# A change to a kernel

A Trainium2 kernel in Tile for eight cores. Each change is traced through the code before it is run; then its result is given, and at the end why.

## The inputs

From the reference program:

~~~python
D_MODEL = 1024
BATCH = 1
SEQ = 512
DEPTH = 2
CHUNK = 64
Q_BLOCK = 128
ROPE_THETA = 10000.0
LN_EPS = 1e-5
RMS_EPS = 1e-6
NEG_INF = -1e30
DEEPNORM_ALPHA = (2.0 * DEPTH) ** 0.25
DEEPNORM_BETA = (8.0 * DEPTH) ** -0.25
MLA_HEADS = 8
MLA_Q_RANK = 384
MLA_KV_RANK = 256
MLA_NOPE = 64
MLA_ROPE = 32
MLA_V = 64
REL_HEADS = 4
REL_DIM = 64
REL_BACK_CHUNKS = 8
MAX_REL_DIST = 256
REL_TABLE = (CHUNK - 1) + MAX_REL_DIST + 1
SWA_Q_HEADS = 4
SWA_KV_HEADS = 2
SWA_GROUP = SWA_Q_HEADS // SWA_KV_HEADS
SWA_DIM = 64
SWA_WINDOW = 128
SWA_BACK_CHUNKS = SWA_WINDOW // CHUNK
MIX_WIDTH = MLA_HEADS * MLA_V + REL_HEADS * REL_DIM + SWA_Q_HEADS * SWA_DIM
IN_SPLITS = [
    MLA_Q_RANK, MLA_KV_RANK, MLA_ROPE,
    REL_HEADS * REL_DIM, REL_HEADS * REL_DIM, REL_HEADS * REL_DIM,
    SWA_Q_HEADS * SWA_DIM, SWA_KV_HEADS * SWA_DIM, SWA_KV_HEADS * SWA_DIM,
]
IN_COLS = int(sum(IN_SPLITS))
IN_SPLIT_POINTS = [int(c) for c in np.cumsum(IN_SPLITS)[:-1]]
PEER_HEADS = 8
def setup_float32(seed: int = 0) -> dict:
    key = jax.random.key(0)
    ks = jax.random.split(key, 17)
    n = lambda k, shape: jax.random.normal(k, shape, dtype=jnp.float32)
    dk = MLA_NOPE + MLA_ROPE
    return {
        'x': n(ks[0], (BATCH, SEQ, D_MODEL)),
        'w_in': n(ks[1], (DEPTH, D_MODEL, IN_COLS)) * D_MODEL ** -0.5,
        'mla_q_norm': 1.0 + 0.01 * n(ks[2], (DEPTH, MLA_Q_RANK)),
        'mla_w_uq': n(ks[3], (DEPTH, MLA_Q_RANK, MLA_HEADS * dk)) * MLA_Q_RANK ** -0.5,
        'mla_kv_norm': 1.0 + 0.01 * n(ks[4], (DEPTH, MLA_KV_RANK)),
        'mla_w_ukv': n(ks[5], (DEPTH, MLA_KV_RANK, MLA_HEADS * (MLA_NOPE + MLA_V))) * MLA_KV_RANK ** -0.5,
        'rel_bias': 0.2 * n(ks[6], (DEPTH, REL_HEADS, REL_TABLE)),
        'swa_sinks': 0.5 * n(ks[7], (DEPTH, SWA_Q_HEADS)),
        'w_out': n(ks[8], (DEPTH, MIX_WIDTH, D_MODEL)) * (MIX_WIDTH ** -0.5 * DEEPNORM_BETA),
        'ln1_g': 1.0 + 0.01 * n(ks[9], (DEPTH, D_MODEL)),
        'ln1_b': 0.01 * n(ks[10], (DEPTH, D_MODEL)),
        'peer_wq': n(ks[11], (DEPTH, D_MODEL, PEER_HEADS * PEER_KEY_DIM)) * D_MODEL ** -0.5,
        'peer_keys': n(ks[12], (DEPTH, PEER_HEADS, 2, N_KEYS, PEER_KEY_DIM // 2)) * (PEER_KEY_DIM // 2) ** -0.5,
        'peer_u': n(ks[13], (DEPTH, N_EXPERTS, D_MODEL)) * D_MODEL ** -0.5,
        'peer_v': n(ks[14], (DEPTH, N_EXPERTS, D_MODEL)) * DEEPNORM_BETA,
        'ln2_g': 1.0 + 0.01 * n(ks[15], (DEPTH, D_MODEL)),
        'ln2_b': 0.01 * n(ks[16], (DEPTH, D_MODEL)),
    }
def setup_float32(seed=0):
    import zlib
    import numpy as np
    out = dict(_drawn_inputs(seed))
    spreads = {}
    factors = {'mla_q_norm': 7.369, 'mla_kv_norm': 6.796, 'swa_sinks': 44.267}
    for name, (base, spread) in spreads.items():
        noise = np.random.default_rng([zlib.crc32(name.encode()), seed]).standard_normal(out[name].shape)
        drawn = base * np.exp(spread * noise) if base else spread * noise
        out[name] = __import__('jax').numpy.asarray(drawn.astype(out[name].dtype))
    for name, factor in factors.items():
        out[name] = (out[name] * factor).astype(out[name].dtype)
    return out
def setup_inputs():
    return {k: jnp.asarray(v).astype(jnp.bfloat16) for k, v in setup_float32(0).items()}
~~~

## The kernel

This version passes the check below. Parts that the changes do not touch are left out, as marked.

~~~python
import ml_dtypes
import numpy as np
import concourse.bass as bass
import concourse.tile as tile
from concourse import mybir
from concourse.kernels.custom_comms.mesh import tile_mesh_alltoall_device, tile_mesh_allgather_device
F32 = mybir.dt.float32
F16 = mybir.dt.float16
BF16 = mybir.dt.bfloat16
I32 = mybir.dt.int32
AF = mybir.ActivationFunctionType
OP = mybir.AluOpType
AX = mybir.AxisListType.X
GROUPS = [list(range(8))]
ALPHA = 4.0 ** 0.25
NEG = -1e30
CORES = ("core_a", "core_b", "hbm")
def input_shard_spec():
    return {
        "x": (None, CORES, None),
        "rel_bias": (None, ("core_a", "core_b"), None),
        "swa_sinks": (None, ("core_a", "core_b")),
        "peer_u": (None, CORES, None),
        "peer_v": (None, CORES, None),
    }
def _tables():
    def rope(dim):
        inv = 10000.0 ** (-np.arange(0, dim, 2, dtype=np.float32) / dim)
        ang = np.arange(512, dtype=np.float32)[:, None] * inv[None, :].astype(np.float32)
        return np.cos(ang).astype(np.float32), np.sin(ang).astype(np.float32)
    c64, s64 = rope(64)
    c32, s32 = rope(32)
    tab = np.zeros((8, 128, 4, 64), np.float32)
# ... lines 34 to 58 left out
    ident = np.eye(128, dtype=np.float32)
    anti = ident[::-1].copy()
    slots = [(a, b) for a in range(16) for b in range(16 // (a + 1))]
    code = np.array([a * 16 + b for a, b in slots], np.int32)
    iconst = np.zeros((128, 128 + 200), np.int32)
    iconst[:, 0:128] = np.arange(128)
    iconst[:, 128:328] = np.tile(code, 4)
# ... lines 66 to 71 left out
def kernel(tc, ins, outs):
# ... lines 73 to 78 left out
    V, S, G, T = nc.vector, nc.scalar, nc.gpsimd, nc.tensor
    with (
        tc.tile_pool(name="sb", bufs=1) as sb,
        tc.tile_pool(name="psum", bufs=8, space=bass.MemoryType.PSUM) as psum,
        tc.tile_pool(name="dram", bufs=1, space=bass.MemoryType.DRAM) as dram,
    ):
        def ps(dtype=F32):
            if dtype == BF16:
                return psum.tile([128, 1024], BF16, tag="ps", name="psb")
            return psum.tile([128, 512], F32, tag="ps", name="psf")
        def sbt(shape, dtype, tag, bufs=None):
            return sb.tile(shape, dtype, tag=tag, name=tag, bufs=bufs)
# ... lines 91 to 102 left out
        ident = identf[:]
# ... lines 104 to 107 left out
        onesm = sbt([128, 128], F32, "onesm")
# ... lines 109 to 111 left out
        CG = ((0, 672), (1312, 1952), (672, 1312))
        def load_win(l, groups):
            if l not in w_in:
                w_in[l] = sbt([128, 8, 1952], BF16, "XU"[l])
            v = ins["w_in"][l].rearrange("(k p) n -> p k n", p=128)
            for c0, c1 in groups:
                for h in range(2):
                    eng = nc.scalar if h == 1 and l == 0 and c0 == 0 else nc.sync
                    eng.dma_start(w_in[l][:, 4 * h:4 * h + 4, c0:c1], v[:, 4 * h:4 * h + 4, c0:c1])
# ... lines 121 to 131 left out
        def put_vecs(tag):
            row, n, cols = vec_rows[tag]
            pv = ps(BF16)
            T.transpose(pv[:, 0:n], row[:], fcb[0:n, 0:n])
            V.tensor_copy(cols[:], pv[:, 0:n])
        load_vecs("vr", nc.scalar, (("mla_q_norm", 3), ("mla_kv_norm", 2)))
        load_win(0, CG[0:1])
        pc = sbt([128, 772], F32, "pc")
        nc.sync.dma_start(pc[:, 0:260], percore_d[bass.ds(pid, 1), :, 0:260].rearrange("o p f -> (o p) f"))
        tab = pc[:, 0:256].rearrange("p (a t) -> p a t", a=4)
        cmask = pc[:, 260:772]
        f_rel = pc[:, 256:257]
        f_swa = pc[:, 257:258]
        sinkadd = pc[:, 258:259]
        def vec(nm, l):
            tag, o, w = vec_off[nm]
            return vec_rows[tag][2][:, o + l * w:o + (l + 1) * w]
        sink_sb = sbt([128, 2], F32, "sink")
        sink_b = sbt([128, 2], BF16, "sinkb")
        hank = {}
        def load_bias(l):
            erow = erows[l]
            V.tensor_copy(erow[0:1, 0:64], erow[0:1, 64:65].to_broadcast([1, 64]))
            V.tensor_copy(erow[0:1, 384:640], erow[0:1, 383:384].to_broadcast([1, 256]))
            ed = dram.tile([1, 640], BF16, tag=f"ed{l}", name=f"ed{l}")
            nc.gpsimd.dma_start(ed[:], erow[:])
# ... lines 158 to 161 left out
            hank[l] = xh
        def bias_tile(l):
            pb = ps(BF16)
            for d in range(4):
                T.transpose(pb[:, (3 - d) * 128:(4 - d) * 128], hank[l][:, d, :], antib)
            b = sbt([128, 512], F32, f"bm{l}")
            V.scalar_tensor_tensor(b[:], pb[:, 0:512], f_rel, cmask, op0=OP.mult, op1=OP.add)
            return b
        def after(dst, src):
            G.tensor_copy(dst, src)
        def load_small(l, gate=None):
            pw = sbt([128, 8192], BF16, "PTG")
            uq = pw[:, 4096:6400].rearrange("p (k n) -> p k n", k=3)
            nc.sync.dma_start(uq, ins["mla_w_uq"][l].rearrange("(k p) n -> p k n", p=128))
            ukv = sbt([128, 2, 1024], BF16, "ukv")
            if l == 1:
                after(ukv[0:1, 0, 0:1], gate)
            nc.sync.dma_start(ukv[:], ins["mla_w_ukv"][l].rearrange("(k p) n -> p k n", p=128))
            small_w[l] = (uq, ukv, pw)
# ... lines 181 to 194 left out
        def perm_c(l):
            wp = small_w[l][2][:, 0:3328].rearrange("p (k n) -> p k n", k=8)
            for hf in range(2):
                for q, eng in ((0, V), (1, V), (2, V), (3, V if l == 0 else G)):
                    s6 = w_in[l][:, 2 * q:2 * q + 2, 1440:1824].rearrange("p k (h two f) -> p k h two f", two=2, f=32)
                    d6 = wp[:, 2 * q:2 * q + 2, 0:384].rearrange("p k (h two f) -> p k h two f", two=2, f=32)
                    eng.tensor_copy(d6[:, :, :, hf, :], s6[:, :, :, 1 - hf, :])
        def load_wout(l, gate):
            wo = sbt([128, 8, 1024], BF16, "Y")
            src = ins["w_out"][l]
            if l == 0:
                after(wo[:, 0:2, 0:1].rearrange("p c o -> p (c o)"), gate[:, 0:2])
            nc.sync.dma_start(wo[0:64, :, :], src[0:512, :].rearrange("(c p) n -> p c n", p=64))
            for t in range(2):
                o = 512 + 256 * t
                nc.sync.dma_start(wo[64:128, t::2, :], src[o:o + 256, :].rearrange("(c p) n -> p c n", p=64))
            return wo
        def load_wq(l, gate):
            wq = sbt([128, 8, 1024], BF16, "Y2")
            after(wq[0:1, 0, 0:1], gate)
            nc.sync.dma_start(wq[:], ins["peer_wq"][l].rearrange("(k p) n -> p k n", p=128))
            return wq
        def load_keys(l, gate):
            kr = sbt([128, 8, 128], BF16, "keyraw")
            after(kr[0:1, 0, 0:65:64], gate[:, 0:2])
            for p in range(2):
                nc.sync.dma_start(kr[:, :, p * 64:(p + 1) * 64], ins["peer_keys"][l, :, p, :, :].rearrange("h n d -> n h d"))
            kt = sbt([128, 8, 128], BF16, "keyT")
            pk = ps(BF16)
            for h in range(8):
                T.transpose(pk[:, h * 128:(h + 1) * 128], kr[:, h, :], identb)
            S.copy(kt[:].rearrange("p h n -> p (h n)"), pk[:])
            return kt
        uTs = {}
        big_raw = {}
        def uT_big(l, e0):
            t = sbt([128, 8, 1024], BF16, "Y2")
            for e in range(8):
                big_raw[l, e0 + e] = t[:, e, :]
            for q in range(2):
                if q == 1 and l == 0:
                    return lambda gate: (after(t[0:1, 4, 0:1], gate), nc.sync.dma_start(t[:, 4:8, :], ins["peer_u"][0, 512:1024, :].rearrange("(e p) n -> p e n", p=128)))
                r = (e0 + 4 * q) * 128
                nc.sync.dma_start(t[:, 4 * q:4 * q + 4, :], ins["peer_u"][l, r:r + 512, :].rearrange("(e p) n -> p e n", p=128))
        def uT_chunks(l, ets, engs, gate=None):
            if l > 1:
                return
            if l not in uTs:
                uTs[l] = sbt([128, 8, 2048], BF16, "UX"[l])
            for n, et in enumerate(ets):
                if (l, et) in big_raw:
                    ur = big_raw[l, et]
                else:
                    urt = sbt([128, 1024], BF16, "uraw", bufs=4)
                    if gate is not None:
                        after(urt[0:1, 0:1], gate)
                    nc.sync.dma_start(urt[:], ins["peer_u"][l, et * 128:(et + 1) * 128, :])
                    ur = urt[:]
                pu = ps(BF16)
                for dt in range(8):
                    T.transpose(pu[:, dt * 128:(dt + 1) * 128], ur[:, dt * 128:(dt + 1) * 128], identb)
                dst = uTs[l][:, :, et * 128:(et + 1) * 128]
                src = pu[:].rearrange("p (a b) -> p a b", a=8)
                if engs[n % len(engs)] == "v":
                    V.tensor_copy(dst, src)
                else:
                    S.copy(dst, src)
        def load_v(l, gate):
            vt = sbt([128, 16, 1024], BF16, "XU"[l])
            after(vt[0:1, 0:16:4, 0:1].rearrange("p c o -> p (c o)"), gate)
# ... lines 265 to 267 left out
        def rstd(y, v, tag, n):
            V.tensor_scalar(y[:].bitcast(I32), v[:].bitcast(I32), -0.5, float(0x5F1FFFF9), op0=OP.mult, op1=OP.add)
            t = sbt([128, n], F32, tag)
            c = -0.703952253
            for m in (2.38924456, 3.0 / c ** 2):
                V.tensor_tensor(t[:], y[:], y[:], op=OP.mult)
                V.tensor_tensor(t[:], t[:], v[:], op=OP.mult)
                V.scalar_tensor_tensor(y[:], t[:], -m, y[:], op0=OP.add, op1=OP.mult)
            return -0.5 * c ** 3
        def residual_norm(pieces, g, b):
            z = sbt([128, 8, 64], F32, "z")
            sq = sbt([128, 8, 64], F32, "t0")
            pm = ps()
            n = len(pieces)
            sts = []
            def stat(i):
                T.matmul(pm[:, 0:128], onesm[:], sts[i][:].rearrange("p a t -> p (a t)"), start=i == 0, stop=i == n - 1, skip_group_check=True)
            for i, (a0, a1, write) in enumerate(pieces):
                zi = z[:, a0:a1, :]
                write(zi)
                if i:
                    stat(i - 1)
                st = sbt([128, 2, 64], F32, "lnst", bufs=2)
                sts.append(st)
                S.activation(sq[:, a0:a1, :], zi, AF.Square)
                V.tensor_reduce(st[:, 0, :], zi.rearrange("p a t -> p t a"), axis=AX, op=OP.add)
                V.tensor_reduce(st[:, 1, :], sq[:, a0:a1, :].rearrange("p a t -> p t a"), axis=AX, op=OP.add)
            stat(n - 1)
            mean = sbt([128, 64], F32, "lnmean")
            V.tensor_scalar(mean[:], pm[:, 0:64], 1.0 / 1024, None, op0=OP.mult)
            m2 = sbt([128, 64], F32, "lnm2")
            V.tensor_tensor(m2[:], mean[:], mean[:], op=OP.mult)
            V.scalar_tensor_tensor(m2[:], pm[:, 64:128], 1.0 / 1024, m2[:], op0=OP.mult, op1=OP.subtract)
            r = sbt([128, 64], F32, "lnr")
            V.tensor_scalar(m2[:], m2[:], 1e-5, None, op0=OP.add)
            c = rstd(r, m2, "lnt", 64)
            for eng, a0, a1 in ((G, 5, 8), (V, 0, 5)):
                za = z[:, a0:a1, :]
                eng.tensor_tensor(za, za, mean[:].unsqueeze(1).to_broadcast([128, a1 - a0, 64]), op=OP.subtract)
                eng.tensor_tensor(za, za, g[:, a0:a1].unsqueeze(2).to_broadcast([128, a1 - a0, 64]), op=OP.mult)
            V.scalar_tensor_tensor(z[:], z[:], c, r[:].unsqueeze(1).to_broadcast([128, 8, 64]), op0=OP.mult, op1=OP.mult)
            return z
        def norm_out(z, b, x, X2):
            bb = b.unsqueeze(2).to_broadcast([128, 8, 64])
            V.tensor_tensor(X2[:, 0], z[:], bb, op=OP.add)
            V.tensor_tensor(x[:], z[:], bb, op=OP.add)
            V.tensor_tensor(X2[:, 1], x[:], X2[:, 0], op=OP.subtract)
# ... lines 315 to 329 left out
        big_rest = uT_big(0, 0)
        def warm(n, rhs):
            pw = ps()
            w = rhs.free_size()
            for _ in range(n):
                T.matmul(pw[:, 0:w], identh[:] if rhs.dtype == F16 else identb, rhs, start=True, stop=True)
        load_vecs("vl", nc.gpsimd, (("ln1_g", 8), ("ln1_b", 8), ("ln2_g", 8), ("ln2_b", 8)))
        warm(16, fcb[:, 0:384])
        Vs = sbt([128, 2, 4, 64], F32, "Vs")
# ... lines 339 to 343 left out
        for l in range(2):
            nhl = 1 if l == 0 else 2
            def xrhs(j, k):
                return xb[:, k, :] if l == 0 else X2[:, j, k, :]
# ... lines 348 to 356 left out
            ]
            def inproj(bk):
                plan = plans[bk]
                nj = nhl if bk == 0 else 1
                full = [p for p in plan if p[2] == 128]
                narrow = [p for p in plan if p[2] < 128]
                for part in (full, narrow):
                    for j in range(nj):
                        for k in range(8):
                            for i, (sl, base, m, which, c0) in enumerate(part):
                                lw = (w if which == "w" else wp)[:, k, c0:c0 + m]
                                T.matmul(pbv[bk][base:base + m, sl, :], lw, xrhs(j, k), start=k + i + j == 0 and part is full,
                                         stop=k == 7 and i == len(part) - 1 and j == nj - 1, skip_group_check=True)
            wp = perm_a(l)
            inproj(0)
            uqp = perm_q(l)
            if l == 0:
                put_vecs("vr")
            else:
                perm_c(l)
                inproj(2)
                uT_chunks(1, range(10, 12), "a")
            A = sbt([128, 8, 4, 64], F32, "Z1")
            G.memset(A[96:128, :, 0:2, :], 0.0)
            lg = sbt([128, 5, 64], F32, "hsq")
            sqt = sbt([128, 5, 64], F32, "sqt")
            S.activation(sqt[:], pbv[0][:, 0:5, :], AF.Square)
            V.tensor_tensor(lg[:, 0:3, :], pbv[0][:, 0:3, :], vec("mla_q_norm", l).unsqueeze(2).to_broadcast([128, 3, 64]), op=OP.mult)
            V.tensor_tensor(lg[:, 3:5, :], pbv[0][:, 3:5, :], vec("mla_kv_norm", l).unsqueeze(2).to_broadcast([128, 2, 64]), op=OP.mult)
            L2 = sbt([128, 2, 5, 64], F16, "lat2")
            S.copy(L2[:, 0], lg[:])
            V.tensor_tensor(L2[:, 1], lg[:], L2[:, 0], op=OP.subtract)
            krs = sbt([128, 2, 64], F32, "krs")
            V.tensor_tensor(krs[64:96], pbv[0][64:96, 5:7, :], tab[64:96, 2:4, :], op=OP.mult)
            pn = ps()
            for j in range(3):
                T.matmul(pn[:, 0:64], onesm[:], sqt[:, j, :], start=j == 0, stop=j == 2)
            for j in range(2):
                T.matmul(pn[:, 64:128], onesm[:], sqt[:, 3 + j, :], start=j == 0, stop=j == 1)
            ms = sbt([128, 2, 64], F32, "rms")
            V.tensor_scalar(ms[:, 0, :], pn[:, 0:64], 96.0 / 384, 96e-6, op0=OP.mult, op1=OP.add)
            V.tensor_scalar(ms[:, 1, :], pn[:, 64:128], 1.0 / 256, 1e-6, op0=OP.mult, op1=OP.add)
            rr = sbt([128, 2, 64], F32, "rr")
            c = rstd(rr[:].rearrange("p a t -> p (a t)"), ms[:].rearrange("p a t -> p (a t)"), "rmst", 128)
            V.tensor_scalar(rr[:], rr[:], c, None, op0=OP.mult)
            rq, rkv = rr[:, 0, :], rr[:, 1, :]
            pkv, pq, pqp = ps(), ps(), ps()
            pkv, pq, pqp = [p[:].rearrange("p (h t) -> p h t", h=8) for p in (pkv, pq, pqp)]
            if l == 1:
                inproj(1)
            for h in range(8):
                for j in range(2):
                    for k in range(3):
                        T.matmul(pqp[64:96, h, :], uqp[:, k, h, :], L2[:, j, k, :], start=k + j == 0, stop=k + j == 3)
            for h in range(8):
                for j in range(2):
                    for k in range(3):
                        T.matmul(pq[0:96, h, :], uq[:, k, h * 96:(h + 1) * 96], L2[:, j, k, :], start=k + j == 0, stop=k + j == 3)
            for h in range(8):
                for j in range(2):
                    for k in range(2):
                        T.matmul(pkv[:, h, :], ukv[:, k, h * 128:(h + 1) * 128], L2[:, j, 3 + k, :], start=k + j == 0, stop=k + j == 2)
            if l == 0:
                perm_c(0)
                inproj(2)
                inproj(1)
            else:
                uT_chunks(1, range(12, 14), "a")
            bc8 = lambda ap: ap.unsqueeze(1).to_broadcast([ap.shape[0], 8, 64])
            sw = sbt([128, 6, 64], F32, "sw")
            c2 = lambda a, n: tab[:, a, :].unsqueeze(1).to_broadcast([128, n, 64])
            V.tensor_tensor(sw[:, 0:2, :], pbv[2][:, 0:2, :], c2(0, 2), op=OP.mult)
            V.tensor_tensor(sw[:, 2:4, :], pbv[2][:, 2:4, :], c2(1, 2), op=OP.mult)
            V.tensor_tensor(sw[:, 4, :], pbv[2][:, 5, :], tab[:, 0, :], op=OP.mult)
            V.tensor_tensor(sw[:, 5, :], pbv[2][:, 4, :], tab[:, 1, :], op=OP.mult)
            for rh in range(2):
                rows = slice(64 * rh, 64 * rh + 64)
                G.tensor_tensor(A[0:64, 2 * rh + 1::4, 2, :], sw[rows, 0:2, :], sw[rows, 2:4, :], op=OP.add)
                V.tensor_tensor(A[0:64, 4 * rh + 1:4 * rh + 4:2, 3, :], sw[rows, 4:5, :].to_broadcast([64, 2, 64]), sw[rows, 5:6, :].to_broadcast([64, 2, 64]), op=OP.add)
            G.tensor_tensor(A[64:96, :, 1, :], bc8(krs[64:96, 0, :]), bc8(krs[64:96, 1, :]), op=OP.add)
            for rh in range(2):
                rows = slice(64 * rh, 64 * rh + 64)
                d0 = 2 * rh
                S.copy(A[64:128, 4 * rh + 1:4 * rh + 4:2, 3, :], pbv[2][rows, 6:7, :].to_broadcast([64, 2, 64]))
                S.copy(A[0:64, d0::4, 2, :], pbv[1][rows, 0:2, :])
                S.copy(A[0:64, d0::4, 3, :], pbv[1][rows, 2:4, :])
                S.copy(A[64:128, d0::4, 3, :], pbv[1][rows, 4:6, :])
            cq = sbt([128, 2, 64], F32, "cq")
            V.tensor_tensor(cq[64:96], tab[64:96, 2:4, :], rq[64:96, :].unsqueeze(1).to_broadcast([32, 2, 64]), op=OP.mult)
            tq = sbt([128, 8, 64], F32, "t0")
            tqp = sbt([128, 8, 64], F32, "t1")
            V.tensor_tensor(tqp[64:96], pqp[64:96], bc8(cq[64:96, 1, :]), op=OP.mult)
            V.tensor_tensor(A[0:64, :, 0, :], pq[0:64], bc8(rq[0:64]), op=OP.mult)
            V.tensor_tensor(tq[64:96], pq[64:96], bc8(cq[64:96, 0, :]), op=OP.mult)
            G.tensor_tensor(A[64:96, :, 0, :], tq[64:96], tqp[64:96], op=OP.add)
            V.tensor_tensor(A[0:64, :, 1, :], pkv[0:64], bc8(rkv[0:64]), op=OP.mult)
            V.tensor_tensor(A[64:128, :, 2, :], pkv[64:128], bc8(rkv[64:128]), op=OP.mult)
            R = sbt([128, 4, 8, 64], F32, "Z2")
            tile_mesh_alltoall_device(tc, R[:], A[:], "R p S s t -> S p s R t", replica_groups=GROUPS)
            Rf = R[:].rearrange("p s r t -> p s (r t)")
            if l == 0:
                G.tensor_scalar(sink_sb[:], sink_b[:], f_swa, sinkadd, op0=OP.mult, op1=OP.add)
            bmt = bias_tile(0) if l == 0 else bm1
            uT_chunks(l, range(0, 4) if l == 0 else range(14, 16), "av")
            if l == 0:
                big_rest(R[0:1, 0, 0, 0:1])
            wo = load_wout(l, R[:, 0, 0, :])
            if l == 1:
                wq = load_wq(1, R[0:1, 0, 0, 0:1])
            uT = uTs[l]
            warm(7 if l == 0 else 12, L2[:].rearrange("p a k t -> p (a k t)")[:, 0:512])
            PTt = sbt([128, 2, 4, 512], F32, "PTG")
            order = [(qt, s) for qt in (3, 2, 1, 0) for s in (1, 0)]
            sps = {}
            def qk(qt, s):
                Lk = 128 * (qt + 1)
                dk = 96 if s == 0 else 64
                qs, ks = (0, 1) if s == 0 else (2, 3)
                p1 = ps()
                tc.keep_in_program_order(T.matmul(p1[:, 0:Lk], Rf[0:dk, qs, qt * 128:(qt + 1) * 128], Rf[0:dk, ks, 0:Lk], start=True, stop=s == 1))
                if s == 0:
                    T.matmul(p1[:, Lk - 64:Lk], mrow[0:1, 0:128], mrow[0:1, 128:192], start=False, stop=True)
                sps[qt, s] = p1
            pin = tc.keep_in_program_order
            Yb = sbt([128, 8, 2, 64], F16, "Yb")
            Pn, nms, pts, pys = {}, {}, {}, {}
            def v_heads(s):
                pt = ps()
                for kt in range(4):
                    pin(T.transpose(pt[:, kt * 128:(kt + 1) * 128], Rf[:, 2 + s, kt * 128:(kt + 1) * 128], ident))
                pin(S.copy(Vs[:, s], pt[:].rearrange("p (k n) -> p k n", k=4)[:, :, 64:128]))
            def soft_max(it):
                qt, s = it
                Lk = 128 * (qt + 1)
                p1 = sps[it]
                P = Pn[it] = sbt([128, 512], F32, "P", bufs=4)
                nm = nms[it] = sbt([128, 4], F32, "nm", bufs=8)
                if s == 0:
                    src = p1
                    pin(V.tensor_reduce(nm[:, 0:1], p1[:, 0:Lk], axis=AX, op=OP.max, negate=True))
                else:
                    src = P
                    pin(V.scalar_tensor_tensor(P[:, 0:Lk], p1[:, 0:Lk], 0.125, bmt[:, 512 - Lk:512], op0=OP.mult, op1=OP.add))
                    pin(V.tensor_reduce(nm[:, 0:1], P[:, 0:Lk], axis=AX, op=OP.max))
                    pin(V.tensor_scalar(nm[:, 0:1], nm[:, 0:1], sink_sb[:, l:l + 1], -1.0, op0=OP.max, op1=OP.mult))
                if s == 1:
                    pin(S.activation(nm[:, 2:3], sink_sb[:, l:l + 1], AF.Exp, bias=nm[:, 0:1]))
                pin(S.activation(P[:, 0:Lk], src[:, 0:Lk], AF.Exp, bias=nm[:, 0:1], accum_out=nm[:, 1:2]))
            def normalise(it):
                qt, s = it
                Lk = 128 * (qt + 1)
                P, nm = Pn[it], nms[it]
                if s == 1:
                    pin(V.tensor_tensor(nm[:, 1:2], nm[:, 1:2], nm[:, 2:3], op=OP.add))
                pin(V.reciprocal(nm[:, 3:4], nm[:, 1:2]))
                pin(G.tensor_scalar(P[:, 0:Lk], P[:, 0:Lk], nm[:, 3:4], 1.0, op0=OP.mult, op1=OP.mult))
            def turn(it):
                qt, s = it
                pt = ps()
                for kt in range(qt + 1):
                    pin(T.transpose(pt[:, kt * 128:(kt + 1) * 128], Pn[it][:, kt * 128:(kt + 1) * 128], ident))
                pts[it] = pt
            def unload(it):
                qt, s = it
                dst = PTt[:, s, 0:qt + 1, qt * 128:(qt + 1) * 128]
                srcp = pts[it][:, 0:128 * (qt + 1)].rearrange("p (k n) -> p k n", n=128)
                pin(V.tensor_copy(dst, srcp) if s == 0 else S.copy(dst, srcp))
            def pv(it):
                qt, s = it
                if qt % 2:
                    pys[s] = ps()
                qc = slice(qt * 128, (qt + 1) * 128)
                for kt in range(qt + 1):
                    pin(T.matmul(pys[s][0:64, qc], Vs[:, s, kt, :], PTt[:, s, kt, qc], start=kt == 0, stop=kt == qt))
            def emit_y(it):
                qt, s = it
                if qt % 2 == 0:
                    rows = slice(64 * s, 64 * s + 64)
                    cs = slice(qt * 128, qt * 128 + 256)
                    rs = slice(2 * qt, 2 * qt + 4)
                    pyv = pys[s][0:64, cs].rearrange("p (r t) -> p r t", t=64)
                    pin(S.copy(Yb[rows, rs, 0, :], pyv))
                    pin(V.tensor_tensor(Yb[rows, rs, 1, :], pyv, Yb[rows, rs, 0, :], op=OP.subtract))
            qk(*order[0])
            for s in range(2):
                v_heads(s)
            for it in order[1:4]:
                qk(*it)
            for i in range(len(order) + 4):
                at = lambda d: order[i - d] if 0 <= i - d < len(order) else None
                if at(0):
                    soft_max(at(0))
                if at(1):
                    normalise(at(1))
                if at(2):
                    turn(at(2))
                if i >= 1 and i + 3 < len(order):
                    qk(*order[i + 3])
                if at(3):
                    unload(at(3))
                if at(3):
                    pv(at(3))
                if at(4):
                    emit_y(at(4))
                if l == 0 and i in (3, 5):
                    uT_chunks(0, [4 + i // 4], "a")
            keyT = load_keys(l, R[0:1, 0, 0, :])
            if l == 0:
                bm1 = bias_tile(1)
                put_vecs("vl")
            Yr = sbt([128, 8, 128], F16, "Yr")
            tile_mesh_alltoall_device(tc, Yr[:], Yb[:].rearrange("p r a t -> p r (a t)"), replica_groups=GROUPS)
            uT_chunks(l, range(6, 8) if l == 0 else [], "av")
            if l == 0:
                wq = load_wq(0, Yb[0:1, 0, 0, 0:1])
            warm(5, Yb[:].rearrange("p r a t -> p (r a t)")[:, 0:512])
            def mix_piece(a0, a1):
                def write(zi):
                    pm = ps()
                    for dt in range(a0, a1):
                        for c in range(8):
                            for j in range(2):
                                T.matmul(pm[:, (dt - a0) * 64:(dt - a0) * 64 + 64], wo[:, c, dt * 128:(dt + 1) * 128], Yr[:, c, j * 64:j * 64 + 64], start=c + j == 0, stop=c + j == 8)
                    V.scalar_tensor_tensor(zi, xT[:, a0:a1, :], ALPHA, pm[:, 0:(a1 - a0) * 64].rearrange("p (a t) -> p a t", t=64), op0=OP.mult, op1=OP.add)
                return (a0, a1, write)
            z = residual_norm([mix_piece(0, 5), mix_piece(5, 8)], vec("ln1_g", l), vec("ln1_b", l))
            x1 = sbt([128, 8, 64], F32, "x1")
            X2 = sbt([128, 2, 8, 64], F16, "X2")
            norm_out(z, vec("ln1_b", l), x1, X2)
            XA = sbt([128, 8, 8, 64], F16, "Z2")
            tile_mesh_allgather_device(tc, XA[:].rearrange("p r k t -> p r (k t)"), X2[:, 0].rearrange("p k t -> p (k t)"), "R p f -> S p R f", replica_groups=GROUPS)
            uT_chunks(l, range(8, 16) if l == 0 else [], "a", R[0:1, 0, 0, 0:1])
            if l == 1:
                warm(18, Yr[:].rearrange("p r f -> p (r f)")[:, 0:512])
            pqh = ps()
            for j in range(2):
                for h in range(8):
                    for k in range(8):
                        T.matmul(pqh[:, h * 64:h * 64 + 64], wq[:, k, h * 128:(h + 1) * 128], X2[:, j, k, :], start=j + h + k == 0, stop=j == 1 and h == 7 and k == 7, skip_group_check=True)
            vt = load_v(l, XA[0:1, 0, 0, 0:4])
            Q2 = sbt([128, 2, 8, 64], F16, "Q2")
            qv = pqh[:].rearrange("p (h t) -> p h t", h=8)
            S.copy(Q2[:, 0], qv)
            V.tensor_tensor(Q2[:, 1], qv, Q2[:, 0], op=OP.subtract)
            act = sbt([128, 16, 512], F16, "Y2")
            hid = {}
            def gemm1_part(et, part):
# ... lines 604 to 610 left out
            def gemm1(ets):
                for et in ets:
                    gemm1_part(et, 0)
                    gemm1_part(et, 1)
# ... lines 615 to 683 left out
            for tb in range(8):
# ... lines 685 to 704 left out
                if tb % 4 == 3:
                    tile_mesh_alltoall_device(tc, Gr[:, hf].rearrange("p r e t -> p r (e t)"), Gm[:, hf, :].rearrange("p (r f) -> p r f", r=8), replica_groups=GROUPS)
            gemm1(range(12, 16))
            for e0, e1 in ((0, 12), (12, 16)):
                for hf in range(2):
                    for et in range(e0, e1):
                        V.tensor_tensor(a5[:, et, hf], a5[:, et, hf], Gr[:, hf, :, et, :], op=OP.mult)
            if l == 0:
                w_in[1] = sbt([128, 8, 1952], BF16, "U")
                after(w_in[1][0:1, 0:8:4, 40:1952:640], Gr[0:1, 1, 0:2, 0, 0:3])
                load_win(1, CG)
                load_small(1, Gr[0:1, 1, 0, 0, 0:1])
            PIECES = ((0, 4), (4, 7), (7, 8))
            Ps = sbt([128, 4096], F16, "Z1")
            Pr = sbt([128, 4096], F16, "Z2")
            pf = None
            def evac(dt, bank, a0, a1):
                dst = Ps[:, a0 * 512:a1 * 512].rearrange("p (r k t) -> p r k t", r=8, t=64)[:, :, dt - a0, :]
                src = bank[:].rearrange("p (r t) -> p r t", r=8)
                if dt % 2 == 0:
                    S.copy(dst, src)
                else:
                    V.tensor_copy(dst, src)
            def send(a0, a1):
                o = slice(a0 * 512, a1 * 512)
                tile_mesh_alltoall_device(tc, Pr[:, o].rearrange("p (r f) -> p r f", r=8), Ps[:, o].rearrange("p (r f) -> p r f", r=8), replica_groups=GROUPS)
            def ffn_piece(a0, a1):
                def write(zi):
                    pf = ps()
                    w64 = (a1 - a0) * 64
                    for r in range(8):
                        T.matmul(pf[:, 0:w64], identh[:], Pr[:, a0 * 512 + r * w64:a0 * 512 + (r + 1) * w64], start=r == 0, stop=r == 7)
                    V.scalar_tensor_tensor(zi, x1[:, a0:a1, :], ALPHA, pf[:, 0:w64].rearrange("p (a t) -> p a t", t=64), op0=OP.mult, op1=OP.add)
                return (a0, a1, write)
# ... lines 739 to 745 left out
            for a0, a1 in PIECES[1:]:
                for dt in range(a0, a1):
                    pd = ps()
                    for et in range(16):
                        T.matmul(pd[:], vt[:, et, dt * 128:(dt + 1) * 128], act[:, et, :], start=et == 0, stop=et == 15)
                    evac(dt, pd, a0, a1)
                send(a0, a1)
            uT_chunks(l + 1, range(0, 4), "av")
            if l == 0:
                uT_big(1, 4)
            last = PIECES[-1][0] * 512
            z = residual_norm([ffn_piece(*p) for p in PIECES], vec("ln2_g", l), vec("ln2_b", l))
            uT_chunks(l + 1, range(4, 10), "a")
            warm(4 if l == 0 else 16, Pr[:, last:last + 512])
            if l == 0:
                xT = sbt([128, 8, 64], F32, "xT")
                X2 = sbt([128, 2, 8, 64], F16, "X2")
                norm_out(z, vec("ln2_b", l), xT, X2)
        xo = sbt([128, 8, 64], BF16, "xb")
        orow = sbt([64, 1024], BF16, "rows")
        oa = sbt([64, 2, 8, 512], BF16, "PTG")
        oall = [oa[:, hf] for hf in range(2)]
        ov = out[0].rearrange("(r t) d -> t r d", r=8)
        for hf in range(2):
            ds = slice(4 * hf, 4 * hf + 4)
            V.tensor_tensor(xo[:, ds, :], z[:, ds, :], vec("ln2_b", 1)[:, ds].unsqueeze(2).to_broadcast([128, 4, 64]), op=OP.add)
            po = ps(BF16)
            for j in range(4):
                T.transpose(po[0:64, j * 128:(j + 1) * 128], xo[:, 4 * hf + j, :], identb)
# ... lines 775 to 779 left out
~~~

## The check

Each version is built for the chip and then run in the instruction-level simulator with its race detector on. The run must end, and the outputs must be finite and agree with the reference within bounds. A version can fail by a data race, a semaphore race, a deadlock, NaN or inf, wrong values, a read of memory that it has not written, or a refusal by the build. The simulator fills memory that was never written with NaN and refuses most reads of bytes that still belong to an earlier tile. Tile gives a tile its slot at its first write; tiles of one tag take their slots in the order in which the code first writes them, while other ready work may be reordered; a deadlock over slots is found when the kernel is built.

## Change 1, to the kernel above

~~~diff
--- before.py
+++ after.py
@@ -146,6 +146,7 @@
         def vec(nm, l):
             tag, o, w = vec_off[nm]
             return vec_rows[tag][2][:, o + l * w:o + (l + 1) * w]
+        sinkadd_e = sbt([128, 1], F32, "sinke")
         sink_sb = sbt([128, 2], F32, "sink")
         sink_b = sbt([128, 2], BF16, "sinkb")
         hank = {}
@@ -228,14 +229,19 @@
         uTs = {}
         big_raw = {}
         def uT_big(l, e0):
-            t = sbt([128, 8, 1024], BF16, "Y2")
+            t = sbt([128, 8, 1024], BF16, "Y2" if l == 0 else "Y")
             for e in range(8):
                 big_raw[l, e0 + e] = t[:, e, :]
-            for q in range(2):
-                if q == 1 and l == 0:
-                    return lambda gate: (after(t[0:1, 4, 0:1], gate), nc.sync.dma_start(t[:, 4:8, :], ins["peer_u"][0, 512:1024, :].rearrange("(e p) n -> p e n", p=128)))
-                r = (e0 + 4 * q) * 128
-                nc.sync.dma_start(t[:, 4 * q:4 * q + 4, :], ins["peer_u"][l, r:r + 512, :].rearrange("(e p) n -> p e n", p=128))
+            def load(q0, q1):
+                nc.sync.dma_start(t[:, q0:q1, :], ins["peer_u"][l, (e0 + q0) * 128:(e0 + q1) * 128, :].rearrange("(e p) n -> p e n", p=128))
+            if l == 0:
+                load(0, 2)
+                def rest(gate):
+                    after(t[0:1, 2, 0:1], gate)
+                    load(2, 8)
+                return rest
+            load(0, 4)
+            load(4, 8)
         def uT_chunks(l, ets, engs, gate=None):
             if l > 1:
                 return
@@ -375,9 +381,12 @@
             else:
                 perm_c(l)
                 inproj(2)
-                uT_chunks(1, range(10, 12), "a")
-            A = sbt([128, 8, 4, 64], F32, "Z1")
-            G.memset(A[96:128, :, 0:2, :], 0.0)
+            A = sbt([128, 2, 8, 2, 64], F32, "Z1")
+            G.memset(A[64:128, 1, :, 1, :], 0.0)
+            R = sbt([128, 2, 2, 8, 64], F32, "Z2")
+            Rf = [R[:, g].rearrange("p s r t -> p s (r t)") for g in range(2)]
+            def exchange(g):
+                tile_mesh_alltoall_device(tc, R[:, g], A[:, g], "R p S s t -> S p s R t", replica_groups=GROUPS)
             lg = sbt([128, 5, 64], F32, "hsq")
             sqt = sbt([128, 5, 64], F32, "sqt")
             S.activation(sqt[:], pbv[0][:, 0:5, :], AF.Square)
@@ -389,10 +398,10 @@
             krs = sbt([128, 2, 64], F32, "krs")
             V.tensor_tensor(krs[64:96], pbv[0][64:96, 5:7, :], tab[64:96, 2:4, :], op=OP.mult)
             pn = ps()
-            for j in range(3):
-                T.matmul(pn[:, 0:64], onesm[:], sqt[:, j, :], start=j == 0, stop=j == 2)
-            for j in range(2):
-                T.matmul(pn[:, 64:128], onesm[:], sqt[:, 3 + j, :], start=j == 0, stop=j == 1)
+            sqs = sbt([128, 2, 64], F32, "rmsq")
+            V.tensor_reduce(sqs[:, 0, :], sqt[:, 0:3, :].rearrange("p a t -> p t a"), axis=AX, op=OP.add)
+            V.tensor_tensor(sqs[:, 1, :], sqt[:, 3, :], sqt[:, 4, :], op=OP.add)
+            T.matmul(pn[:, 0:128], onesm[:], sqs[:].rearrange("p a t -> p (a t)"), start=True, stop=True)
             ms = sbt([128, 2, 64], F32, "rms")
             V.tensor_scalar(ms[:, 0, :], pn[:, 0:64], 96.0 / 384, 96e-6, op0=OP.mult, op1=OP.add)
             V.tensor_scalar(ms[:, 1, :], pn[:, 64:128], 1.0 / 256, 1e-6, op0=OP.mult, op1=OP.add)
@@ -400,91 +409,105 @@
             c = rstd(rr[:].rearrange("p a t -> p (a t)"), ms[:].rearrange("p a t -> p (a t)"), "rmst", 128)
             V.tensor_scalar(rr[:], rr[:], c, None, op0=OP.mult)
             rq, rkv = rr[:, 0, :], rr[:, 1, :]
-            pkv, pq, pqp = ps(), ps(), ps()
-            pkv, pq, pqp = [p[:].rearrange("p (h t) -> p h t", h=8) for p in (pkv, pq, pqp)]
-            if l == 1:
-                inproj(1)
-            for h in range(8):
-                for j in range(2):
-                    for k in range(3):
-                        T.matmul(pqp[64:96, h, :], uqp[:, k, h, :], L2[:, j, k, :], start=k + j == 0, stop=k + j == 3)
-            for h in range(8):
-                for j in range(2):
-                    for k in range(3):
-                        T.matmul(pq[0:96, h, :], uq[:, k, h * 96:(h + 1) * 96], L2[:, j, k, :], start=k + j == 0, stop=k + j == 3)
-            for h in range(8):
-                for j in range(2):
-                    for k in range(2):
-                        T.matmul(pkv[:, h, :], ukv[:, k, h * 128:(h + 1) * 128], L2[:, j, 3 + k, :], start=k + j == 0, stop=k + j == 2)
-            if l == 0:
+            bc8 = lambda ap, n=8: ap.unsqueeze(1).to_broadcast([ap.shape[0], n, 64])
+            def latent_heads():
+                cq = sbt([128, 2, 64], F32, "cq")
+                V.tensor_tensor(cq[64:96], tab[64:96, 2:4, :], rq[64:96, :].unsqueeze(1).to_broadcast([32, 2, 64]), op=OP.mult)
+                pq, pqp = [ps()[:].rearrange("p (h t) -> p h t", h=8) for _ in range(2)]
+                pkv = [ps()[:, 0:256].rearrange("p (h t) -> p h t", h=4) for _ in range(2)]
+                for h in range(8):
+                    for j in range(2):
+                        for k in range(3):
+                            T.matmul(pqp[64:96, h, :], uqp[:, k, h, :], L2[:, j, k, :], start=k + j == 0, stop=k + j == 3)
+                for h in range(8):
+                    for j in range(2):
+                        for k in range(3):
+                            T.matmul(pq[0:96, h, :], uq[:, k, h * 96:(h + 1) * 96], L2[:, j, k, :], start=k + j == 0, stop=k + j == 3)
+                for h in range(8):
+                    for j in range(2):
+                        for k in range(2):
+                            T.matmul(pkv[h // 4][:, h % 4, :], ukv[:, k, h * 128:(h + 1) * 128], L2[:, j, 3 + k, :], start=k + j == 0, stop=k + j == 2)
+                tq = sbt([128, 8, 64], F32, "t0")
+                tqp = sbt([128, 8, 64], F32, "t1")
+                V.tensor_tensor(tqp[64:96], pqp[64:96], bc8(cq[64:96, 1, :]), op=OP.mult)
+                V.tensor_tensor(tq[64:96], pq[64:96], bc8(cq[64:96, 0, :]), op=OP.mult)
+                G.tensor_tensor(A[64:96, 0, :, 0, :], tq[64:96], tqp[64:96], op=OP.add)
+                V.tensor_tensor(A[0:64, 0, :, 0, :], pq[0:64], bc8(rq[0:64]), op=OP.mult)
+                for hf in range(2):
+                    hs = slice(4 * hf, 4 * hf + 4)
+                    V.tensor_tensor(A[0:64, 0, hs, 1, :], pkv[hf][0:64], bc8(rkv[0:64], 4), op=OP.mult)
+                    for sl in range(2):
+                        r0 = 64 + 32 * sl
+                        V.tensor_tensor(A[96:128, 0, hs, sl, :], pkv[hf][r0:r0 + 32], bc8(rkv[r0:r0 + 32], 4), op=OP.mult)
+                exchange(0)
+            def banded_heads():
+                sw = sbt([128, 6, 64], F32, "sw")
+                c2 = lambda a, n: tab[:, a, :].unsqueeze(1).to_broadcast([128, n, 64])
+                V.tensor_tensor(sw[:, 0:2, :], pbv[2][:, 0:2, :], c2(0, 2), op=OP.mult)
+                V.tensor_tensor(sw[:, 2:4, :], pbv[2][:, 2:4, :], c2(1, 2), op=OP.mult)
+                V.tensor_tensor(sw[:, 4, :], pbv[2][:, 5, :], tab[:, 0, :], op=OP.mult)
+                V.tensor_tensor(sw[:, 5, :], pbv[2][:, 4, :], tab[:, 1, :], op=OP.mult)
+                for rh in range(2):
+                    rows = slice(64 * rh, 64 * rh + 64)
+                    G.tensor_tensor(A[0:64, 1, 2 * rh + 1::4, 0, :], sw[rows, 0:2, :], sw[rows, 2:4, :], op=OP.add)
+                    V.tensor_tensor(A[0:64, 1, 4 * rh + 1:4 * rh + 4:2, 1, :], sw[rows, 4:5, :].to_broadcast([64, 2, 64]), sw[rows, 5:6, :].to_broadcast([64, 2, 64]), op=OP.add)
+                for rh in range(2):
+                    rows = slice(64 * rh, 64 * rh + 64)
+                    d0 = 2 * rh
+                    S.copy(A[64:128, 1, 4 * rh + 1:4 * rh + 4:2, 0, :], pbv[2][rows, 6:7, :].to_broadcast([64, 2, 64]))
+                    S.copy(A[0:64, 1, d0::4, 0, :], pbv[1][rows, 0:2, :])
+                    S.copy(A[0:64, 1, d0::4, 1, :], pbv[1][rows, 2:4, :])
+                    S.copy(A[64:128, 1, d0::4, 0, :], pbv[1][rows, 4:6, :])
+                exchange(1)
+            G.tensor_tensor(A[64:96, 0, :, 1, :], bc8(krs[64:96, 0, :]), bc8(krs[64:96, 1, :]), op=OP.add)
+            if l == 0:
+                latent_heads()
                 perm_c(0)
                 inproj(2)
                 inproj(1)
+                banded_heads()
             else:
-                uT_chunks(1, range(12, 14), "a")
-            bc8 = lambda ap: ap.unsqueeze(1).to_broadcast([ap.shape[0], 8, 64])
-            sw = sbt([128, 6, 64], F32, "sw")
-            c2 = lambda a, n: tab[:, a, :].unsqueeze(1).to_broadcast([128, n, 64])
-            V.tensor_tensor(sw[:, 0:2, :], pbv[2][:, 0:2, :], c2(0, 2), op=OP.mult)
-            V.tensor_tensor(sw[:, 2:4, :], pbv[2][:, 2:4, :], c2(1, 2), op=OP.mult)
-            V.tensor_tensor(sw[:, 4, :], pbv[2][:, 5, :], tab[:, 0, :], op=OP.mult)
-            V.tensor_tensor(sw[:, 5, :], pbv[2][:, 4, :], tab[:, 1, :], op=OP.mult)
-            for rh in range(2):
-                rows = slice(64 * rh, 64 * rh + 64)
-                G.tensor_tensor(A[0:64, 2 * rh + 1::4, 2, :], sw[rows, 0:2, :], sw[rows, 2:4, :], op=OP.add)
-                V.tensor_tensor(A[0:64, 4 * rh + 1:4 * rh + 4:2, 3, :], sw[rows, 4:5, :].to_broadcast([64, 2, 64]), sw[rows, 5:6, :].to_broadcast([64, 2, 64]), op=OP.add)
-            G.tensor_tensor(A[64:96, :, 1, :], bc8(krs[64:96, 0, :]), bc8(krs[64:96, 1, :]), op=OP.add)
-            for rh in range(2):
-                rows = slice(64 * rh, 64 * rh + 64)
-                d0 = 2 * rh
-                S.copy(A[64:128, 4 * rh + 1:4 * rh + 4:2, 3, :], pbv[2][rows, 6:7, :].to_broadcast([64, 2, 64]))
-                S.copy(A[0:64, d0::4, 2, :], pbv[1][rows, 0:2, :])
-                S.copy(A[0:64, d0::4, 3, :], pbv[1][rows, 2:4, :])
-                S.copy(A[64:128, d0::4, 3, :], pbv[1][rows, 4:6, :])
-            cq = sbt([128, 2, 64], F32, "cq")
-            V.tensor_tensor(cq[64:96], tab[64:96, 2:4, :], rq[64:96, :].unsqueeze(1).to_broadcast([32, 2, 64]), op=OP.mult)
-            tq = sbt([128, 8, 64], F32, "t0")
-            tqp = sbt([128, 8, 64], F32, "t1")
-            V.tensor_tensor(tqp[64:96], pqp[64:96], bc8(cq[64:96, 1, :]), op=OP.mult)
-            V.tensor_tensor(A[0:64, :, 0, :], pq[0:64], bc8(rq[0:64]), op=OP.mult)
-            V.tensor_tensor(tq[64:96], pq[64:96], bc8(cq[64:96, 0, :]), op=OP.mult)
-            G.tensor_tensor(A[64:96, :, 0, :], tq[64:96], tqp[64:96], op=OP.add)
-            V.tensor_tensor(A[0:64, :, 1, :], pkv[0:64], bc8(rkv[0:64]), op=OP.mult)
-            V.tensor_tensor(A[64:128, :, 2, :], pkv[64:128], bc8(rkv[64:128]), op=OP.mult)
-            R = sbt([128, 4, 8, 64], F32, "Z2")
-            tile_mesh_alltoall_device(tc, R[:], A[:], "R p S s t -> S p s R t", replica_groups=GROUPS)
-            Rf = R[:].rearrange("p s r t -> p s (r t)")
+                inproj(1)
+                banded_heads()
+                latent_heads()
+            last = R[0:1, 1 - l, 0, 0, 0:4]
+            tc.keep_in_program_order(S.activation(sinkadd_e[:], sinkadd, AF.Exp))
             if l == 0:
                 G.tensor_scalar(sink_sb[:], sink_b[:], f_swa, sinkadd, op0=OP.mult, op1=OP.add)
-            bmt = bias_tile(0) if l == 0 else bm1
-            uT_chunks(l, range(0, 4) if l == 0 else range(14, 16), "av")
-            if l == 0:
-                big_rest(R[0:1, 0, 0, 0:1])
-            wo = load_wout(l, R[:, 0, 0, :])
+            if l == 0:
+                uT_chunks(0, range(2), "av")
+                big_rest(last[:, 0:1])
+            wo = load_wout(l, R[:, 1 - l, 0, 0, 0:4])
             if l == 1:
-                wq = load_wq(1, R[0:1, 0, 0, 0:1])
+                wq = load_wq(1, last[:, 0:1])
             uT = uTs[l]
-            warm(7 if l == 0 else 12, L2[:].rearrange("p a k t -> p (a k t)")[:, 0:512])
+            if l == 0:
+                warm(7, L2[:].rearrange("p a k t -> p (a k t)")[:, 0:512])
             PTt = sbt([128, 2, 4, 512], F32, "PTG")
-            order = [(qt, s) for qt in (3, 2, 1, 0) for s in (1, 0)]
+            order = [(qt, s) for s in (l, 1 - l) for qt in (3, 2, 1, 0)]
             sps = {}
             def qk(qt, s):
                 Lk = 128 * (qt + 1)
                 dk = 96 if s == 0 else 64
-                qs, ks = (0, 1) if s == 0 else (2, 3)
                 p1 = ps()
-                tc.keep_in_program_order(T.matmul(p1[:, 0:Lk], Rf[0:dk, qs, qt * 128:(qt + 1) * 128], Rf[0:dk, ks, 0:Lk], start=True, stop=s == 1))
+                tc.keep_in_program_order(T.matmul(p1[:, 0:Lk], Rf[s][0:dk, 0, qt * 128:(qt + 1) * 128], Rf[s][0:dk, 1, 0:Lk], start=True, stop=s == 1))
                 if s == 0:
                     T.matmul(p1[:, Lk - 64:Lk], mrow[0:1, 0:128], mrow[0:1, 128:192], start=False, stop=True)
                 sps[qt, s] = p1
+            bmt = None if l == 0 else bm1
             pin = tc.keep_in_program_order
             Yb = sbt([128, 8, 2, 64], F16, "Yb")
-            Pn, nms, pts, pys = {}, {}, {}, {}
+            Pn, nms, pts, pys, vts = {}, {}, {}, {}, {}
             def v_heads(s):
                 pt = ps()
+                vts[s] = pt[:, 0:256].rearrange("p (k n) -> p k n", k=4)
                 for kt in range(4):
-                    pin(T.transpose(pt[:, kt * 128:(kt + 1) * 128], Rf[:, 2 + s, kt * 128:(kt + 1) * 128], ident))
-                pin(S.copy(Vs[:, s], pt[:].rearrange("p (k n) -> p k n", k=4)[:, :, 64:128]))
+                    cs = slice(kt * 128, (kt + 1) * 128)
+                    if s == 0:
+                        for sl in range(2):
+                            pin(T.transpose(vts[s][:, kt, 32 * sl:32 * sl + 32], Rf[0][96:128, sl, cs], ident[96:128, 96:128]))
+                    else:
+                        pin(T.transpose(vts[s][:, kt, :], Rf[1][64:128, 0, cs], ident[64:128, 64:128]))
             def soft_max(it):
                 qt, s = it
                 Lk = 128 * (qt + 1)
@@ -537,36 +560,39 @@
                     pyv = pys[s][0:64, cs].rearrange("p (r t) -> p r t", t=64)
                     pin(S.copy(Yb[rows, rs, 0, :], pyv))
                     pin(V.tensor_tensor(Yb[rows, rs, 1, :], pyv, Yb[rows, rs, 0, :], op=OP.subtract))
-            qk(*order[0])
-            for s in range(2):
-                v_heads(s)
-            for it in order[1:4]:
+            for it in order[:2]:
                 qk(*it)
+            v_heads(l)
             for i in range(len(order) + 4):
                 at = lambda d: order[i - d] if 0 <= i - d < len(order) else None
+                if i == 2 and l == 0:
+                    bmt = bias_tile(0)
                 if at(0):
                     soft_max(at(0))
+                if i in (1, 4):
+                    sv = l if i == 1 else 1 - l
+                    pin(S.copy(Vs[:, sv], vts[sv]))
                 if at(1):
                     normalise(at(1))
                 if at(2):
                     turn(at(2))
-                if i >= 1 and i + 3 < len(order):
-                    qk(*order[i + 3])
+                if i + 2 < len(order):
+                    qk(*order[i + 2])
+                if i == 3:
+                    v_heads(1 - l)
                 if at(3):
                     unload(at(3))
                 if at(3):
                     pv(at(3))
                 if at(4):
                     emit_y(at(4))
-                if l == 0 and i in (3, 5):
-                    uT_chunks(0, [4 + i // 4], "a")
-            keyT = load_keys(l, R[0:1, 0, 0, :])
+            keyT = load_keys(l, last)
             if l == 0:
                 bm1 = bias_tile(1)
                 put_vecs("vl")
             Yr = sbt([128, 8, 128], F16, "Yr")
             tile_mesh_alltoall_device(tc, Yr[:], Yb[:].rearrange("p r a t -> p r (a t)"), replica_groups=GROUPS)
-            uT_chunks(l, range(6, 8) if l == 0 else [], "av")
+            uT_chunks(l, range(2, 8) if l == 0 else range(12, 16), "av")
             if l == 0:
                 wq = load_wq(0, Yb[0:1, 0, 0, 0:1])
             warm(5, Yb[:].rearrange("p r a t -> p (r a t)")[:, 0:512])
@@ -585,7 +611,7 @@
             norm_out(z, vec("ln1_b", l), x1, X2)
             XA = sbt([128, 8, 8, 64], F16, "Z2")
             tile_mesh_allgather_device(tc, XA[:].rearrange("p r k t -> p r (k t)"), X2[:, 0].rearrange("p k t -> p (k t)"), "R p f -> S p R f", replica_groups=GROUPS)
-            uT_chunks(l, range(8, 16) if l == 0 else [], "a", R[0:1, 0, 0, 0:1])
+            uT_chunks(l, range(8, 16) if l == 0 else [], "a", R[0:1, 1, 0, 0, 0:1])
             if l == 1:
                 warm(18, Yr[:].rearrange("p r f -> p (r f)")[:, 0:512])
             pqh = ps()
@@ -714,6 +740,7 @@
                 after(w_in[1][0:1, 0:8:4, 40:1952:640], Gr[0:1, 1, 0:2, 0, 0:3])
                 load_win(1, CG)
                 load_small(1, Gr[0:1, 1, 0, 0, 0:1])
+                uT_big(1, 4)
             PIECES = ((0, 4), (4, 7), (7, 8))
             Ps = sbt([128, 4096], F16, "Z1")
             Pr = sbt([128, 4096], F16, "Z2")
@@ -751,11 +778,9 @@
                     evac(dt, pd, a0, a1)
                 send(a0, a1)
             uT_chunks(l + 1, range(0, 4), "av")
-            if l == 0:
-                uT_big(1, 4)
             last = PIECES[-1][0] * 512
             z = residual_norm([ffn_piece(*p) for p in PIECES], vec("ln2_g", l), vec("ln2_b", l))
-            uT_chunks(l + 1, range(4, 10), "a")
+            uT_chunks(l + 1, range(4, 12), "a")
             warm(4 if l == 0 else 16, Pr[:, last:last + 512])
             if l == 0:
                 xT = sbt([128, 8, 64], F32, "xT")
~~~

### Trace

**Step 1, hunks in diff order.**
- h1: `sinkadd_e`, a new [128,1] F32 tile, tag "sinke".
- h2: `uT_big` uses tag "Y2" for l=0 and "Y" for l=1. Layer 0 loads row blocks 0–1, then 2–7 behind a gate.
- h3: `uT_chunks(1, 10..11)` is removed here. A becomes [128,2,8,2,64] in Z1 and R [128,2,2,8,64] in Z2. `Rf` is a list, and `exchange(g)` is new.
- h4: the squares are summed into `sqs` (tag "rmsq"), then one matmul writes `pn[:, 0:128]`.
- h5: `latent_heads` and `banded_heads` fill A[:,0] and A[:,1]. Also here: an Exp into `sinkadd_e`, gates from `last`, a new `order`, `vts`, and a new `v_heads`.
- h6: the attention loop. Prefetch depth is 2, the Vs copies sit at i=1 and 4, `bias_tile(0)` at i=2, `v_heads(1-l)` at i=3. Chunk ranges move.
- h7–h9: the gate index on R, the place of `uT_big(1, 4)`, and the range 4..11.

**Step 2, `sinkadd_e`.** The activation reads `pc[:, 258:259]`, inside columns 0:260, which the DMA loads. The result is never read. The values come from `_tables`, which is left out.

**Step 3, `uT_big` and tag "Y".** Does any raw chunk outlive its slot? In layer 0, t serves et 0–7. Blocks 0–1 are read by `uT_chunks(0, range(2), "av")`, and 2–7 by `range(2, 8)`. The next Y2 tile, `wq` from `load_wq(0, ...)`, is first written after both in the code. In layer 1, t in "Y" serves et 4–11. All are read by `uT_chunks(l + 1, range(4, 12), "a")` at the end of layer 0, before `load_wout(1)` writes the next Y tile. An earlier Y tile, wo of layer 0, was last read in `mix_piece`. No cycle appears among these.

The gate shapes hold: `last` is [1,4], `last[:,0:1]` is [1,1], and `t[0:1, 2, 0:1]` is [1,1]. In `load_wout` the gate is [128,4] cut to two columns, against a [128,2] destination.

**Step 4, chunk coverage.** Layer 0 writes 0–1, 2–7 and 8–15. Layer 1 writes 0–3, 4–11 and 12–15. Each is complete before the gemm1 code, whose body is left out.

**Step 5, is all of A written before it is sent?**
- Group 1, slot 0, rows 0:64: `2 * rh + 1::4` gives heads 1,5 and 3,7; `d0::4` gives 0,4 and 2,6. That is all eight.
- Group 1, slot 0, rows 64:128: `4 * rh + 1:4 * rh + 4:2` gives 1,3,5,7, and `d0::4` gives the even heads.
- Group 1, slot 1: rows 0:64 get the same two sets, and rows 64:128 get the memset.
- Group 0: rows 0:64 come from pq and pkv. Rows 64:96 come from tq+tqp in slot 0 and krs in slot 1. Rows 96:128 of both slots come from `pkv[hf][r0:r0 + 32]`, r0 = 64 and 96.

The vector instructions that fill group 0 have one PSUM input and one SBUF input starting on the same partition. A is covered.

**Step 6, norm sums.** `sqs[:, 0]` sums j=0..2 and `sqs[:, 1]` sums j=3,4. One matmul with `onesm` gives the same two column groups that `ms` reads. Equal up to rounding.

**Step 7, `v_heads`.** For s=0 the input is `Rf[0][96:128, sl, cs]`, 32 rows at partition 96, with `ident[96:128, 96:128]`; the output is [128,32] at column 32·sl. For s=1 it is 64 rows at partition 64 with the matching identity block. Could row tiles collide in one bank? The Trainium skill's PSUM page warns of TensorE writes from different row tiles into one bank × quadrant. Within one `pt` every transpose uses the same row range, so that warning is not met. Slots 0 and 1 hold v dims 0–31 and 32–63, in the right column order. The copies at i=1 and i=4 precede the first `pv` of each s, at i=3 and i=7.

**Step 8, PSUM slots in the loop.** In code order, at worst two score banks, two `pts`, one `vts` and two `pys` are live, seven of eight. `pb` at i=2 is consumed at once. For l=0, `bmt` is assigned at i=2, and the first s=1 softmax is at i=4.

**Step 9, does the new `order` keep `pys` intact?** The order is now `[(qt, s) for s in (l, 1 - l) for qt in (3, 2, 1, 0)]`. For l=0 it reads (3,0), (2,0), (1,0), (0,0), (3,1), (2,1), (1,1), (0,1). `pv` has `if qt % 2: pys[s] = ps()`. `emit_y` acts at even qt and reads `pys[s][0:64, cs]`. In the loop body `pv(at(3))` stands before `emit_y(at(4))`. By hand for l=0:
- i=3: pv(3,0) makes bank B0 and writes columns 384:512.
- i=4: pv(2,0) writes B0 columns 256:384. emit_y(3,0) does nothing, since qt is odd.
- i=5: pv(1,0) sets `pys[0] = ps()`, a new tile B1, and writes its columns 128:256. Then emit_y(2,0) has cs = 256:512 and looks up `pys[0]`, which is now B1.

The old order had (3,1),(3,0),(2,1),(2,0),(1,1): emit_y(2,1) came at i=6 and the replacing pv(1,1) at i=7. The reorder removes that gap.

**Step 10, are B1's columns 256:512 written by anyone?** pv(1,0) writes 128:256 and pv(0,0) at i=6 writes 0:128. No other instruction writes B1. So `S.copy(Yb[rows, rs, 0, :], pyv)` reads 256 columns that this tile never wrote. The bank's bytes there are left from an earlier tile or were never filled. The matmuls into B0 are never read at all.

Does Python late binding rescue it? No: the lookup happens when `emit_y` runs, and by then the dictionary entry is replaced.

**Step 11, the other groups.** emit_y(0,0) at i=7 runs after pv(3,1), which changes only `pys[1]`, so it reads B1's 0:256 correctly. At i=9, pv(1,1) replaces `pys[1]` before emit_y(2,1), and the fault repeats. Layer 1 repeats it with s swapped.

**Step 12, remaining hunks.** The gate `R[0:1, 1, 0, 0, 0:1]` matches the new five-dimensional R. Both exchanges run in the same code order on every core. The helper's body is not printed, but nothing printed orders them wrongly.

**Step 13, weighing.** One fault stands and it is certain on every schedule: at i=5 of layer 0, `emit_y` reads columns 256:512 of a fresh PSUM tile. Wrong values would follow if the read were let through, but the simulator refuses bytes of an earlier tile and holds NaN in unwritten ones, so the read itself should be met first. The forecast is a failure by reading memory this tile never wrote.

Verdict before the run: it reads memory that it has not written, or goes out of bounds (chance of passing: 3 in 100).

### Result

The version read memory that it had not written, or went out of bounds.

~~~text
concourse.bass_interp.WorkerFailure: Worker process crashed during simulation: 1 (exit code 1), 2 (exit code 1), 3 (exit code 1), 4 (exit code 1), 5 (exit code 1), 6 (exit code 1), 7 (exit code 1), 8 (exit code 1)
Worker 1 raised RuntimeError: Attempt to read data for psum tensor psf_734 (id: 31) accessed memory that's potentially conflicting with
- psf_625 (line 88, id: 15)
- psf_683 (line 88, id: 23)
~~~

## Trying a fix

Steps 9 to 11 found this fault: psf_734 is plausibly B1, and psf_625 and psf_683 are earlier tiles on its bytes. `emit_y` must look up `pys[s]` before `pv` replaces it. Exchanging those calls serves both s in both layers and keeps the new `order`.

~~~diff
--- before.py
+++ after.py
@@ -583,8 +583,8 @@
                 if at(3):
                     unload(at(3))
+                if at(4):
+                    emit_y(at(4))
                 if at(3):
                     pv(at(3))
-                if at(4):
-                    emit_y(at(4))
             keyT = load_keys(l, last)
             if l == 0:
~~~

At i=5 and i=9 `emit_y` now reads the tile filled at the two previous turns, columns 256:512, before `pv` takes a new one. At i=7 and i=11 it reads columns 0:256 of the second tile, complete by then. No tile is added, so slots should suffice. The remaining risk is a fault in the split exchange or the moved weight loads that the crash hid. Chance of passing: 86 in 100.

The patched version passed the check.

The run confirms that reading the old `pys[s]` tile before replacing it ends the refused read; the patched version was not run on a chip. The patch cures the fault, and the change's new `order` stays. It gives up only the place of the `pv` matmuls ahead of the `emit_y` copies in code order. Another place to mend is the key: one tile serves two items, so it could be stored under `(qt // 2, s)`.

## Why change 1 failed

A tile must be read through the handle of the tile whose matmuls wrote those columns; a later tile in the same dictionary entry does not carry them. That such a read is refused comes from the statement of the check. Before the change `s` alternated, so the replacing `pv` came one trip after the `emit_y`. On a chip (not run), Yb rows for `qt` 2 and 3 would take stale PSUM contents, so the output would be wrong.

The trace in hindsight. The forecast was right, and steps 9 to 11 decided it.

Step 8's seven is too high: it adds maxima that do not meet in code order, since the second `vts` is last read at the top of trip 4 and a second `pys` tile is not allocated before trip 5. Its conclusion that eight slots are enough stands.

Steps 2, 4 and 12 rested partly on lines that are not printed, and said so. The patched version's pass bears out the rest as simulated: the Y and Y2 slots, the coverage of A and the two exchanges stood unchanged in it, and it fitted the eight PSUM slots.

To carry over. When a loop's item order is changed in a software pipeline, check every dictionary keyed by part of the item: the lagging reader must run before a later item replaces the entry under the same key, or the key must tell the two tiles apart.
